# Regrouping of retention and sliding-window heads over PSUM banks, a zero-padded retention state, and revised waits in expert selection and the embedding step

A Trainium2 kernel in raw Bass, reviewed for correctness before it was run.

## The reference

~~~python
import jax, jax.numpy as jnp
from jax import lax
import numpy as np
D_MODEL = 1024
BATCH = 1
SEQ = 512
DEPTH = 1
HEAD_DIM = 64
RET_HEADS = 8
SWA_Q_HEADS = 8
SWA_KV_HEADS = 2
SWA_GROUP = SWA_Q_HEADS // SWA_KV_HEADS
RET_WIDTH = RET_HEADS * HEAD_DIM
SWA_Q_WIDTH = SWA_Q_HEADS * HEAD_DIM
SWA_KV_WIDTH = SWA_KV_HEADS * HEAD_DIM
MIX_WIDTH = RET_WIDTH + SWA_Q_WIDTH
IN_SPLITS = (RET_WIDTH, RET_WIDTH, RET_WIDTH, RET_WIDTH, SWA_Q_WIDTH, SWA_KV_WIDTH, SWA_KV_WIDTH)
IN_WIDTH = sum(IN_SPLITS)
RET_CHUNK = 128
ROPE_BASE = 10000.0
WINDOW = 128
SWA_BLOCK = 128
PEER_HEADS = 8
PEER_KEYS = 128
PEER_EXPERTS = PEER_KEYS * PEER_KEYS
PEER_QDIM = 256
PEER_HALF = PEER_QDIM // 2
PEER_TOPK = 16
PEER_TOKEN_BLOCK = 128
PLE_DIM = 256
EPS = 1e-6
kernel_name = "hybrid_retention_swa_peer_block"
def rmsnorm(x, g):
    xf = x.astype(jnp.float32)
    y = xf * lax.rsqrt(jnp.mean(xf * xf, axis=-1, keepdims=True) + EPS)
    return (y * g.astype(jnp.float32)).astype(x.dtype)
def head_layernorm(x):
    xf = x.astype(jnp.float32)
    mu = jnp.mean(xf, axis=-1, keepdims=True)
    xc = xf - mu
    var = jnp.mean(xc * xc, axis=-1, keepdims=True)
    return (xc * lax.rsqrt(var + EPS)).astype(x.dtype)
def rotary(x, pos):
    d = x.shape[-1]
    half = d // 2
    freqs = ROPE_BASE ** (-jnp.arange(half, dtype=jnp.float32) / half)
    ang = pos[:, None] * freqs[None, :]
    c = jnp.cos(ang)[None, :, None, :]
    s = jnp.sin(ang)[None, :, None, :]
    x1, x2 = x[..., :half], x[..., half:]
    out = jnp.concatenate([x1 * c - x2 * s, x1 * s + x2 * c], axis=-1)
    return out.astype(x.dtype)
def retention_chunkwise(q, k, v):
    B, S, H, d = q.shape
    C = RET_CHUNK
    NC = S // C
    gamma = 1.0 - jnp.exp2(-5.0 - jnp.arange(H, dtype=jnp.float32))
    log_g = jnp.log(gamma)
    k = k * (d ** -0.5)
    qc = q.reshape(B, NC, C, H, d)
    kc = k.reshape(B, NC, C, H, d)
    vc = v.reshape(B, NC, C, H, d)
    idx = jnp.arange(C)
    rel = idx[:, None] - idx[None, :]
    dec = jnp.where(rel[None] >= 0,
                    jnp.exp(log_g[:, None, None] * jnp.maximum(rel, 0)[None].astype(jnp.float32)),
                    0.0)
    att = jnp.einsum('bnihd,bnjhd->bnhij', qc, kc) * dec[None, None]
    o_intra = jnp.einsum('bnhij,bnjhe->bnihe', att, vc)
    w_k = jnp.exp(log_g[None, :] * (C - 1 - idx)[:, None].astype(jnp.float32))
    kv = jnp.einsum('bnjhd,jh,bnjhe->bnhde', kc, w_k, vc)
    chunk_decay = jnp.exp(log_g * C)
    def step(state, kv_n):
        return state * chunk_decay[None, :, None, None] + kv_n, state
    init = jnp.zeros((B, H, d, d), dtype=kv.dtype)
    _, prev = lax.scan(step, init, jnp.moveaxis(kv, 1, 0))
    prev = jnp.moveaxis(prev, 0, 1)
    w_q = jnp.exp(log_g[None, :] * (idx + 1)[:, None].astype(jnp.float32))
    o_cross = jnp.einsum('bnihd,bnhde->bnihe', qc, prev) * w_q[None, None, :, :, None]
    return (o_intra + o_cross).reshape(B, S, H, d)
def sliding_window_sink_attention(q, k, v, sinks):
    B, S, Hq, d = q.shape
    L = SWA_BLOCK
    NB = S // L
    qb = q.reshape(B, NB, L, SWA_KV_HEADS, SWA_GROUP, d)
    kb = k.reshape(B, NB, L, SWA_KV_HEADS, d)
    vb = v.reshape(B, NB, L, SWA_KV_HEADS, d)
    pad = ((0, 0), (1, 0), (0, 0), (0, 0), (0, 0))
    kcat = jnp.concatenate([jnp.pad(kb, pad)[:, :-1], kb], axis=2)
    vcat = jnp.concatenate([jnp.pad(vb, pad)[:, :-1], vb], axis=2)
    s = jnp.einsum('bnqhgd,bnkhd->bnhgqk', qb, kcat).astype(jnp.float32) * (d ** -0.5)
    qi = jnp.arange(L)[:, None]
    ki = jnp.arange(2 * L)[None, :]
    rel = qi + L - ki
    band = (rel >= 0) & (rel < WINDOW)
    mask = band[None] & ((jnp.arange(NB) > 0)[:, None, None] | (ki >= L)[None])
    s = jnp.where(mask[None, :, None, None], s, -jnp.inf)
    sink = sinks.astype(jnp.float32).reshape(SWA_KV_HEADS, SWA_GROUP)[None, None, :, :, None, None]
    m = jnp.maximum(jnp.max(s, axis=-1, keepdims=True), sink)
    e = jnp.exp(s - m)
    pr = e / (jnp.sum(e, axis=-1, keepdims=True) + jnp.exp(sink - m))
    o = jnp.einsum('bnhgqk,bnkhd->bnqhgd', pr.astype(v.dtype), vcat)
    return o.reshape(B, S, Hq * d)
def peer_ffn(h, w_query, sub_keys, emb_u, emb_v):
    B, S, D = h.shape
    q = (h @ w_query).reshape(B, S, PEER_HEADS, 2, PEER_HALF)
    sc = jnp.einsum('bshpc,pkc->bshpk', q, sub_keys).astype(jnp.float32)
    top_s, top_i = lax.top_k(sc, PEER_TOPK)
    cand_s = top_s[..., 0, :, None] + top_s[..., 1, None, :]
    cand_i = top_i[..., 0, :, None] * PEER_KEYS + top_i[..., 1, None, :]
    cand_s = cand_s.reshape(B, S, PEER_HEADS, PEER_TOPK * PEER_TOPK)
    cand_i = cand_i.reshape(B, S, PEER_HEADS, PEER_TOPK * PEER_TOPK)
    best_s, pos = lax.top_k(cand_s, PEER_TOPK)
    expert = jnp.take_along_axis(cand_i, pos, axis=-1)
    gate = jax.nn.softmax(best_s, axis=-1).astype(h.dtype)
    T = B * S
    nblk = T // PEER_TOKEN_BLOCK
    hb = h.reshape(nblk, PEER_TOKEN_BLOCK, D)
    eb = expert.reshape(nblk, PEER_TOKEN_BLOCK, PEER_HEADS, PEER_TOPK)
    gb = gate.reshape(nblk, PEER_TOKEN_BLOCK, PEER_HEADS, PEER_TOPK)
    def block(args):
        hx, ex, gx = args
        u = emb_u[ex]
        a = jnp.einsum('td,thkd->thk', hx, u)
        act = jax.nn.gelu(a, approximate=False) * gx
        vv = emb_v[ex]
        return jnp.einsum('thk,thkd->td', act, vv)
    y = lax.map(block, (hb, eb, gb))
    return y.reshape(B, S, D)
def setup_inputs(seed: int = 0) -> dict:
    key = jax.random.key(seed)
    ks = jax.random.split(key, 16)
    f32 = jnp.float32
    nrm = lambda k, shape, scale: jax.random.normal(k, shape, f32) * scale
    return {
        "x": nrm(ks[0], (BATCH, SEQ, D_MODEL), 1.0),
        "p": nrm(ks[1], (DEPTH, BATCH, SEQ, PLE_DIM), 1.0),
        "g_mix": 1.0 + nrm(ks[2], (DEPTH, D_MODEL), 0.02),
        "w_in": nrm(ks[3], (DEPTH, D_MODEL, IN_WIDTH), D_MODEL ** -0.5),
        "q_norm": 1.0 + nrm(ks[4], (DEPTH, HEAD_DIM), 0.02),
        "k_norm": 1.0 + nrm(ks[5], (DEPTH, HEAD_DIM), 0.02),
        "sinks": nrm(ks[6], (DEPTH, SWA_Q_HEADS), 0.5),
        "w_out": nrm(ks[7], (DEPTH, MIX_WIDTH, D_MODEL), MIX_WIDTH ** -0.5),
        "g_ffn": 1.0 + nrm(ks[8], (DEPTH, D_MODEL), 0.02),
        "peer_w_query": nrm(ks[9], (DEPTH, D_MODEL, PEER_HEADS * PEER_QDIM), D_MODEL ** -0.5),
        "peer_sub_keys": nrm(ks[10], (DEPTH, 2, PEER_KEYS, PEER_HALF), PEER_HALF ** -0.5),
        "peer_u": nrm(ks[11], (DEPTH, PEER_EXPERTS, D_MODEL), D_MODEL ** -0.5),
        "peer_v": nrm(ks[12], (DEPTH, PEER_EXPERTS, D_MODEL), 0.3),
        "g_ple": 1.0 + nrm(ks[13], (DEPTH, D_MODEL), 0.02),
        "w_ple_gate": nrm(ks[14], (DEPTH, D_MODEL, D_MODEL), D_MODEL ** -0.5),
        "w_ple_proj": nrm(ks[15], (DEPTH, PLE_DIM, D_MODEL), PLE_DIM ** -0.5),
    }
def reference(x, p, g_mix, w_in, q_norm, k_norm, sinks, w_out, g_ffn,
              peer_w_query, peer_sub_keys, peer_u, peer_v, g_ple, w_ple_gate, w_ple_proj):
    B, S, _ = x.shape
    pos = jnp.arange(S, dtype=jnp.float32)
    split_pts = list(np.cumsum(IN_SPLITS)[:-1])
    for i in range(DEPTH):
        h = rmsnorm(x, g_mix[i])
        proj = h @ w_in[i]
        rq, rk, rv, rg, sq, sk, sv = jnp.split(proj, split_pts, axis=-1)
        rq = rotary(rq.reshape(B, S, RET_HEADS, HEAD_DIM), pos)
        rk = rotary(rk.reshape(B, S, RET_HEADS, HEAD_DIM), pos)
        rv = rv.reshape(B, S, RET_HEADS, HEAD_DIM)
        ro = head_layernorm(retention_chunkwise(rq, rk, rv)).reshape(B, S, RET_WIDTH)
        ro = jax.nn.silu(rg) * ro.astype(rg.dtype)
        sq = rmsnorm(sq.reshape(B, S, SWA_Q_HEADS, HEAD_DIM), q_norm[i])
        sk = rmsnorm(sk.reshape(B, S, SWA_KV_HEADS, HEAD_DIM), k_norm[i])
        sv = sv.reshape(B, S, SWA_KV_HEADS, HEAD_DIM)
        so = sliding_window_sink_attention(sq, sk, sv, sinks[i])
        mixed = jnp.concatenate([ro, so.astype(ro.dtype)], axis=-1)
        x = x + mixed @ w_out[i]
        h = rmsnorm(x, g_ffn[i])
        x = x + peer_ffn(h, peer_w_query[i], peer_sub_keys[i], peer_u[i], peer_v[i]).astype(x.dtype)
        gate = jax.nn.sigmoid(rmsnorm(x, g_ple[i]) @ w_ple_gate[i])
        x = x + gate * (p[i] @ w_ple_proj[i])
    return x
_drawn_inputs = setup_inputs
def setup_inputs(seed=0):
    import zlib
    import numpy as np
    out = dict(_drawn_inputs(seed))
    spreads = {}
    factors = {'q_norm': 8.0, 'k_norm': 7.856, 'sinks': 64.0, 'g_ffn': 3.023, 'g_ple': 49.04}
    for name, (base, spread) in spreads.items():
        noise = np.random.default_rng([zlib.crc32(name.encode()), seed]).standard_normal(out[name].shape)
        drawn = base * np.exp(spread * noise) if base else spread * noise
        out[name] = __import__('jax').numpy.asarray(drawn.astype(out[name].dtype))
    for name, factor in factors.items():
        out[name] = (out[name] * factor).astype(out[name].dtype)
    return out
~~~

## The kernel before

This version failed with a data race:

~~~text
PsumBankConflict: PSUM bank conflict (core 0): PE WRITE(bank0) and the earlier PE WRITE(bank0) both use PSUM bank 0, partitions 0-31, and nothing orders them: the earlier instruction is PE instruction #857 and engine PE is only synchronized with PE instructions through #856. PSUM collision: two Tensor Engine matmuls from different row tiles (stationary operands at SBUF partitions 0 and 64, tiling mode 64x128) write the same PSUM bank quadrant (partitions 0-127 and 0-127) without ordering. The PE array runs different row tiles of one tiling mode concurrently; on trn2 this is NRT error 1004 (PSUM_COLLISION) at 4 or more fp32 columns per matmul and silently wrong sums at 1-2 columns. Order the two with a semaphore wait, or put them on different banks. (neuron-cc's scheduler fences such pairs, in a pass concourse does not run; Tile serializes the accesses to each PSUM bank.)
Prior Instruction I-754 :  PE Matmult out=[dt.float32@bank0_set:[[512, 128], [1, 128]]] in=[dt.float32@rqT_set:[[2048, 64], [1, 128]], dt.float32@rkT_set:[[2048, 64], [1, 128]]] start_tensor_calc=True stop_tensor_calc=True tile_size=(64, 128) tile_position=(0, 0) 
Current Instruction I-755 :  PE Matmult out=[dt.float32@bank0_set+128:[[512, 128], [1, 128]]] in=[dt.float32@rqT_set+131072:[[2048, 64], [1, 128]], dt.float32@rkT_set+131072:[[2048, 64], [1, 128]]] start_tensor_calc=True stop_tensor_calc=True tile_size=(64, 128) tile_position=(64, 0) 
~~~

Parts that the change does not touch are left out, as marked.

~~~python
from contextlib import ExitStack
import concourse.bass as bass
from concourse import mybir
F32 = mybir.dt.float32
F32R = mybir.dt.float32r
F16 = mybir.dt.float16
U32 = mybir.dt.uint32
I32 = mybir.dt.int32
ALU = mybir.AluOpType
ACT = mybir.ActivationFunctionType
AX = mybir.AxisListType
P = 128
D = 1024
SEQ = 512
TB = SEQ // P
KC = D // P
HD = 64
RH = 8
QH = 8
KVH = 2
RW = RH * HD
IN_W = 4 * RW + QH * HD + 2 * KVH * HD
RQ, RK, RV, RG, SQ, SK, SV = 0, RW, 2 * RW, 3 * RW, 4 * RW, 4 * RW + QH * HD, 4 * RW + (QH + KVH) * HD
IN_PANELS = 8
IN_PW = IN_W // IN_PANELS
BANK = 512
PH = 8
KEYS = 128
TOPK = 16
HALVES = 2 * PH
PICKS = PH * TOPK
TILES = KEYS
GROUP = 4
PLE = 256
EPS = 1e-6
NEG = -3.0e38
GATE_SCALE = 4096.0
TCH = 32
GST = 64
class Chain:
    def __init__(self, eng, sem):
        self.eng, self.sem, self.n, self.off = eng, sem, 0, 0
    def step(self, ins):
        ins.then_inc(self.sem, 1)
        self.n += 1
    def settle(self):
        self.eng.wait_ge(self.sem, self.off + self.n)
def split_product(pe, out, pairs):
    last = None
    for n, ((ah, al), (bh, bl)) in enumerate(pairs):
        pe.matmul(out, ah, bh, start=(n == 0), stop=False)
        pe.matmul(out, ah, bl, start=False, stop=False)
        last = pe.matmul(out, al, bh, start=False, stop=(n == len(pairs) - 1))
    return last
def to_transposed_parts(nc, sem, psum, tag, src, gain, hT_hi, hT_lo, ident, normalize):
    with ExitStack() as ctx:
        sumsq = ctx.enter_context(nc.sbuf_tensor(f"{tag}_sumsq", [P, TB], F32))
        mean = ctx.enter_context(nc.sbuf_tensor(f"{tag}_mean", [P, TB], F32))
        inv = ctx.enter_context(nc.sbuf_tensor(f"{tag}_inv", [P, TB], F32))
        rstd = ctx.enter_context(nc.sbuf_tensor(f"{tag}_rstd", [P, TB], F32))
        square = ctx.enter_context(nc.sbuf_tensor(f"{tag}_square", [P, D], F32))
        xn = ctx.enter_context(nc.sbuf_tensor(f"{tag}_xn", [P, TB, D], F32)) if normalize else src
# ... lines 63 to 81 left out
        def _(dve):
            if normalize:
                chain = Chain(dve, dve_steps)
                dve.wait_ge(sq_done, TB)
                chain.step(dve.tensor_scalar(mean[:, :], sumsq[:, :], 1.0 / D, EPS, ALU.mult, ALU.add))
# ... lines 87 to 89 left out
                for tb in range(TB):
                    dve.tensor_scalar(xn[:, tb, :], src[:, tb, :], rstd[:, tb:tb + 1], None,
                                      ALU.mult).then_inc(xn_done, 1)
            for kc in range(KC):
# ... lines 94 to 99 left out
        def _(pe):
            if normalize:
                pe.wait_ge(xn_done, TB)
            for kc in range(KC):
                for tb in range(TB):
                    last = pe.transpose(psum[kc][:, tb * P:(tb + 1) * P], xn[:, tb, kc * P:(kc + 1) * P],
                                        ident[:, :])
                last.then_inc(transposed, 1)
def project(nc, sem, psum, tag, panels, n_panels, width, chunks, hT_hi, hT_lo, evacuate, transposed=False):
    with ExitStack() as ctx:
        raw = [ctx.enter_context(nc.sbuf_tensor(f"{tag}_raw{i}", [P, chunks, width], F32)) for i in range(2)]
        w_hi = [ctx.enter_context(nc.sbuf_tensor(f"{tag}_whi{i}", [P, chunks, width], F32R)) for i in range(2)]
        w_lo = [ctx.enter_context(nc.sbuf_tensor(f"{tag}_wlo{i}", [P, chunks, width], F32R)) for i in range(2)]
# ... lines 113 to 150 left out
        def _(pe):
            with pe.Fori(0, n_pairs) as pair:
                for i in range(2):
                    pe.wait_ge(lo_done, pair * 2 + i + 3)
                    for u in range(units):
# ... lines 156 to 164 left out
                        last = split_product(pe, out, pairs)
                        last.then_inc(bank_full, 1)
                    pe.wait_ge(bank_full, pair * 2 * units + i * units + units)
                    pe.sem_inc(panel_used, 1)
# ... lines 169 to 176 left out
def hybrid_layer(nc, x, p_t, g_mix, w_in, q_norm, k_norm, sinks, w_out, g_ffn, w_query, keys_t, peer_u, peer_v,
                 g_ple, w_gate, w_ple, ident_c, cos_c, sin_c, decay_c, wq_c, wk_c, chunk_c, mask_c, out):
    gates_dram = nc.dram_tensor("gates", [TILES, P, SEQ], F32).ap()
    with ExitStack() as ctx:
        def sb(name, shape, dt=F32):
            return ctx.enter_context(nc.sbuf_tensor(name, shape, dt))
        def sem(name):
            return ctx.enter_context(nc.semaphore(name))
        psum = [ctx.enter_context(nc.psum_tensor(f"bank{i}", [P, BANK], F32)) for i in range(8)]
# ... lines 186 to 194 left out
        with ExitStack() as mixer:
            proj = mixer.enter_context(nc.sbuf_tensor("proj", [P, TB, IN_W], F32))
# ... lines 197 to 206 left out
        with ExitStack() as peer:
            picks = [peer.enter_context(nc.sbuf_tensor(n, [P, TB, PICKS], F32))
                     for n in ("pick_i1", "pick_i2", "pick_gate")]
            with ExitStack() as route:
                qT = route.enter_context(nc.sbuf_tensor("qT", [P, HALVES, SEQ], F32))
# ... lines 212 to 220 left out
def attention(nc, sem, psum, proj, ident, hT_hi, hT_lo, q_norm, k_norm, sinks,
              cos_c, sin_c, decay_c, wq_c, wk_c, chunk_c, mask_c):
    PAIRS = RH // 2
    with ExitStack() as ctx:
        def sb(name, shape, dt=F32):
            return ctx.enter_context(nc.sbuf_tensor(name, shape, dt))
# ... lines 227 to 242 left out
def prepare(nc, sem, psum, proj, ident, q_norm, k_norm, cos_c, sin_c, wq_c, wk_c,
            rqT, rkT, rqwT, sqT, skT, kw, small, loads):
    PAIRS = RH // 2
    NH = QH + KVH
    HALF = HD // 2
    with ExitStack() as ctx:
        def sb(name, shape, dt=F32):
            return ctx.enter_context(nc.sbuf_tensor(name, shape, dt))
# ... lines 251 to 273 left out
        def _(dve):
# ... lines 275 to 307 left out
            dve.sem_inc(norm_ready, 1)
            for pair in range(PAIRS):
                dve.wait_ge(tr_evac, pair + 1)
                chain.step(dve.tensor_tensor(rqwT[:, pair, :].rearrange("p (t i) -> p t i", t=TB),
                                             rqT[:, pair, :].rearrange("p (t i) -> p t i", t=TB),
                                             wq[:, pair, :].unsqueeze(1).broadcast_to([P, TB, P]), ALU.mult))
        jobs = []
        for part, dst in ((0, rqT), (1, rkT)):
            for pair in range(PAIRS):
                jobs.append((lambda tb, h=part * RH + 2 * pair: rot[:, tb, h:h + 2, :].rearrange("p h d -> p (h d)"),
                             dst[:, pair, :], None))
        for pair in range(PAIRS):
            jobs.append((lambda tb, c=SQ + pair * P: proj[:, tb, c:c + P], sqT[:, pair, :], qn))
        for g in range(KVH):
            jobs.append((lambda tb, g=g: skn[:, tb, g, :, :].rearrange("p w d -> p (w d)"), skT[:, g, :], kn))
        @block.tensor
        def _(pe):
            for n, (source, _, gain) in enumerate(jobs):
                if n == 0:
                    pe.wait_ge(rot_ready, 1)
                if n == 2 * PAIRS:
                    pe.wait_ge(norm_ready, 1)
                if n >= 8:
                    pe.wait_ge(tr_evac, n - 7)
                for tb in range(TB):
                    last = pe.transpose(psum[n % 8][:, tb * P:(tb + 1) * P], source(tb), ident[:, :])
                last.then_inc(tr_full, 1)
        @block.scalar
        def _(act):
            act.wait_ge(inv_ready, 1)
            act.activation(rstd, inv, ACT.Sqrt).then_inc(rstd_ready, 1)
            for n, (_, dst, gain) in enumerate(jobs):
                act.wait_ge(tr_full, n + 1)
                if n == 0:
                    act.wait_ge(loaded, 16 * len(all_loads))
                act.activation(dst, psum[n % 8][:, :], ACT.Copy,
                               scale=gain[:, 0:1] if gain is not None else 1.0).then_inc(tr_evac, 1)
def retention(nc, sem, psum, proj, rqT, rkT, rqwT, kw, decay, chunk, mixed):
    PAIRS = RH // 2
    HH = RH // 2
    with ExitStack() as ctx:
        def sb(name, shape, dt=F32):
            return ctx.enter_context(nc.sbuf_tensor(name, shape, dt))
        attn = sb("attn", [P, RH, P])
        state = sb("state", [P, PAIRS, HD])
        ret = sb("ret", [P, TB, RH, HD])
        sq = sb("ret_sq", [P, TB, RH, HD])
        gate = sb("ret_gate", [P, TB, RW])
        stats = sb("ret_stats", [P, 5, TB * RH])
        score_full, attn_done, out_full, kv_full = sem("score_full"), sem("attn_done"), sem("out_full"), sem("kv_full")
        state_done, out_copied, steps = sem("state_done"), sem("out_copied"), sem("ret_steps")
        silu_done, inv_done, root_done = sem("silu_done"), sem("ret_inv"), sem("ret_root")
        block = ctx.enter_context(nc.Block())
        def half(h):
            return slice((h % 2) * HD, (h % 2 + 1) * HD)
        @block.tensor
        def _(pe):
            for n in range(TB):
                t = slice(n * P, (n + 1) * P)
                for b in range(2):
                    if n:
                        pe.wait_ge(attn_done, 2 * (n - 1) + b + 1)
                    for h in range(b * HH, (b + 1) * HH):
                        last = pe.matmul(psum[b][:, (h % HH) * P:(h % HH + 1) * P], rkT[half(h), h // 2, t],
                                         rqT[half(h), h // 2, t], start=True, stop=True)
                    last.then_inc(score_full, 1)
                if n < TB - 1:
                    if n:
                        pe.wait_ge(state_done, n)
                    for pair in range(PAIRS):
                        last = pe.matmul(psum[2][:, pair * P:(pair + 1) * P], kw[:, n, pair * P:(pair + 1) * P],
                                         proj[:, n, RV + pair * P:RV + (pair + 1) * P], start=True, stop=True)
                    last.then_inc(kv_full, 1)
                if n >= 2:
                    pe.wait_ge(out_copied, n - 1)
                pe.wait_ge(attn_done, 2 * n + 2)
                if n:
                    pe.wait_ge(state_done, n)
                for h in range(RH):
                    o = psum[4 + n % 2][:, h * HD:(h + 1) * HD]
                    last = pe.matmul(o, attn[:, h, :], proj[:, n, RV + h * HD:RV + (h + 1) * HD],
                                     start=True, stop=(n == 0))
                    if n:
                        last = pe.matmul(o, rqwT[half(h), h // 2, t], state[half(h), h // 2, :],
                                         start=False, stop=True)
                last.then_inc(out_full, 1)
        @block.vector
        def _(dve):
            chain = Chain(dve, steps)
            for n in range(TB):
                for b in range(2):
                    dve.wait_ge(score_full, 2 * n + b + 1)
                    if n:
                        dve.wait_ge(out_full, n)
                    dve.tensor_tensor(attn[:, b * HH:(b + 1) * HH, :].rearrange("p h i -> p (h i)"), psum[b][:, :],
                                      decay[:, b * HH:(b + 1) * HH, :].rearrange("p h i -> p (h i)"),
                                      ALU.mult).then_inc(attn_done, 1)
                if n < TB - 1:
                    dve.wait_ge(kv_full, n + 1)
                    if n:
                        dve.wait_ge(out_full, n + 1)
                    for par in range(2):
                        rows = slice(par * HD, (par + 1) * HD)
                        kv = psum[2][rows, :].rearrange("p (a c) -> p a c", a=PAIRS)[:, :, par * HD:(par + 1) * HD]
                        if n:
                            for pair in range(PAIRS):
                                last = dve.scalar_tensor_tensor(
                                    out=state[rows, pair, :], in0=state[rows, pair, :], scalar=chunk[rows, pair:pair + 1],
                                    in1=kv[:, pair, :], op0=ALU.mult, op1=ALU.add)
                                chain.step(last)
                        else:
                            chain.step(dve.tensor_copy(state[rows, :, :], kv))
                    chain.settle()
                    dve.sem_inc(state_done, 1)
            total, mean, ssq, var, inv = (stats[:, i, :].rearrange("p (t h) -> p t h", t=TB) for i in range(5))
            dve.wait_ge(out_copied, TB)
            def flat(a):
                return a.rearrange("p t h -> p (t h)")
            r3 = ret[:, :, :, :].rearrange("p t h d -> p (t h) d")
            s3 = sq[:, :, :, :].rearrange("p t h d -> p (t h) d")
            chain.step(dve.tensor_reduce(flat(total), r3, AX.X, ALU.add))
            chain.settle()
            chain.step(dve.tensor_scalar(flat(mean), flat(total), 1.0 / HD, None, ALU.mult))
            chain.settle()
            chain.step(dve.tensor_tensor(r3, r3, flat(mean).unsqueeze(2).broadcast_to([P, TB * RH, HD]), ALU.subtract))
# ... lines 433 to 447 left out
        def _(act):
            for n in range(TB):
                act.wait_ge(out_full, n + 1)
                act.activation(ret[:, n, :, :].rearrange("p h d -> p (h d)"), psum[4 + n % 2][:, :],
                               ACT.Copy).then_inc(out_copied, 1)
            act.activation(gate[:, :, :], proj[:, :, RG:SQ], ACT.Silu).then_inc(silu_done, 1)
            act.wait_ge(inv_done, 1)
            act.activation(stats[:, 0, :], stats[:, 4, :], ACT.Sqrt).then_inc(root_done, 1)
def sliding_window(nc, sem, psum, proj, sqT, skT, ident, mask, sink, mixed):
    SCALE = float(HD) ** -0.5
    with ExitStack() as ctx:
        def sb(name, shape, dt=F32):
            return ctx.enter_context(nc.sbuf_tensor(name, shape, dt))
        masked = sb("masked", [P, QH, 2 * P])
        prob = sb("prob", [P, QH, 2 * P])
        probT = sb("probT", [P, QH, 2, P])
        st = sb("swa_stats", [P, 8, QH])
        top, m, negm, sink_gap, sink_e, row_sum, den, rden = (st[:, i, :] for i in range(8))
        s_full, s_read, negm_ready, exp_done = sem("s_full"), sem("s_read"), sem("negm_ready"), sem("exp_done")
        pt_full, pt_copied, o_full, o_done, steps = (sem("pt_full"), sem("pt_copied"), sem("o_full"),
                                                     sem("o_done"), sem("swa_steps"))
        block = ctx.enter_context(nc.Block())
        blocks_of = [1] + [2] * (TB - 1)
        pt_banks = [0]
        for n in range(TB):
            pt_banks.append(pt_banks[-1] + 2 * blocks_of[n])
        @block.tensor
        def _(pe):
            for n in range(TB):
                nb = blocks_of[n]
                for b in range(4):
                    if n:
                        pe.wait_ge(s_read, 4 * (n - 1) + b + 1)
                    for h in (2 * b, 2 * b + 1):
                        half = slice((h % 2) * HD, (h % 2 + 1) * HD)
                        last = pe.matmul(psum[b][:, (h % 2) * 256:(h % 2) * 256 + nb * P],
                                         sqT[half, h // 2, n * P:(n + 1) * P],
                                         skT[half, h // (QH // KVH), (n + 1 - nb) * P:(n + 1) * P],
                                         start=True, stop=True)
                    last.then_inc(s_full, 1)
                done = pt_banks[n]
                for q in range(2 * nb):
                    if done + q >= 2:
                        pe.wait_ge(pt_copied, done + q - 1)
                    for k in range(4):
                        h, kb = (4 * q + k) // nb, (4 * q + k) % nb
                        pe.wait_ge(exp_done, QH * n + h + 1)
                        last = pe.transpose(psum[4 + (done + q) % 2][:, k * P:(k + 1) * P],
                                            prob[:, h, kb * P:(kb + 1) * P], ident[:, :])
                    last.then_inc(pt_full, 1)
                pe.wait_ge(pt_copied, pt_banks[n + 1])
                if n >= 1:
                    pe.wait_ge(o_done, n)
                for h in range(QH):
                    for kb in range(nb):
                        vb = n + 1 - nb + kb
                        vc = SV + (h // (QH // KVH)) * HD
                        last = pe.matmul(psum[6][:, h * HD:(h + 1) * HD], probT[:, h, kb, :],
                                         proj[:, vb, vc:vc + HD], start=(kb == 0), stop=(kb == nb - 1))
                last.then_inc(o_full, 1)
        @block.vector
        def _(dve):
            chain = Chain(dve, steps)
            for n in range(TB):
                nb = blocks_of[n]
                if n:
                    dve.wait_ge(exp_done, QH * n)
                for b in range(4):
                    dve.wait_ge(s_full, 4 * n + b + 1)
                    dve.tensor_tensor(masked[:, 2 * b:2 * b + 2, 0:nb * P],
                                      psum[b][:, :].rearrange("p (h k) -> p h k", h=2)[:, :, 0:nb * P],
                                      mask[:, 2 * P - nb * P:2 * P].unsqueeze(1).broadcast_to([P, 2, nb * P]),
                                      ALU.add).then_inc(s_read, 1)
                dve.wait_ge(s_read, 4 * n + 4)
                chain.step(dve.tensor_reduce(top, masked[:, :, 0:nb * P], AX.X, ALU.max))
                chain.settle()
                chain.step(dve.scalar_tensor_tensor(out=m, in0=top, scalar=SCALE, in1=sink[:, :],
                                                    op0=ALU.mult, op1=ALU.max))
                chain.settle()
                chain.step(dve.tensor_scalar(negm, m, -1.0, None, ALU.mult))
                chain.step(dve.tensor_tensor(sink_gap, sink[:, :], m, ALU.subtract))
                chain.settle()
# ... lines 530 to 540 left out
        def _(act):
            for n in range(TB):
                nb = blocks_of[n]
                act.wait_ge(negm_ready, n + 1)
                act.activation(sink_e, sink_gap, ACT.Exp)
                for h in range(QH):
                    act.activation(prob[:, h, 0:nb * P], masked[:, h, 0:nb * P], ACT.Exp, bias=negm[:, h:h + 1],
                                   scale=SCALE, accum_out=row_sum[:, h:h + 1]).then_inc(exp_done, 1)
                flat = probT[:, :, 0:nb, :]
                for q in range(2 * nb):
                    act.wait_ge(pt_full, pt_banks[n] + q + 1)
                    if n and q == 0:
                        act.wait_ge(o_full, n)
                    heads = 4 // nb
                    act.activation(flat[:, q * heads:(q + 1) * heads, :, :],
                                   psum[4 + (pt_banks[n] + q) % 2][:, :].rearrange("p (h k i) -> p h k i", h=heads, k=nb),
                                   ACT.Copy).then_inc(pt_copied, 1)
def choose_experts(nc, sem, psum, qT, keys_t, picks):
    pick_i1, pick_i2, pick_gate = picks
    with ExitStack() as ctx:
        def sb(name, shape, dt=F32):
            return ctx.enter_context(nc.sbuf_tensor(name, shape, dt))
# ... lines 563 to 577 left out
        total, inv = sb("gate_total", [P, PH]), sb("gate_inv", [P, PH])
        loaded, iota_done, sc_full, sc_free = sem("keys_loaded"), sem("iota_done"), sem("sc_full"), sem("sc_free")
        gap_ready, exp_ready, steps = sem("gap_ready"), sem("exp_ready"), sem("topk_steps")
        block = ctx.enter_context(nc.Block())
        @block.sync
# ... lines 583 to 585 left out
        def _(pool):
            pool.iota(iota_i[:, :], pattern=[[1, TOPK]], base=0, channel_multiplier=0).then_inc(iota_done, 1)
        @block.tensor
        def _(pe):
            pe.wait_ge(loaded, 16)
            for tb in range(TB):
                if tb:
                    pe.wait_ge(sc_free, tb)
                for hp in range(HALVES):
                    last = pe.matmul(psum[hp // 4][:, (hp % 4) * KEYS:(hp % 4 + 1) * KEYS],
                                     qT[:, hp, tb * P:(tb + 1) * P], keys[:, hp % 2, :], start=True, stop=True)
                last.then_inc(sc_full, 1)
        @block.scalar
        def _(act):
            act.preload_act_table(ACT.Exp)
            with act.Fori(0, TB) as tb:
                act.wait_ge(gap_ready, tb + 1)
                act.activation(expd[:, :, :], gap[:, :, :], ACT.Exp).then_inc(exp_ready, 1)
        @block.vector
        def _(dve):
            chain = Chain(dve, steps)
            def score(hp):
                return psum[hp // 4][:, (hp % 4) * KEYS:(hp % 4 + 1) * KEYS]
            dve.wait_ge(iota_done, 1)
            chain.step(dve.tensor_copy(iota[:, :], iota_i[:, :]))
            chain.settle()
            PER_BLOCK = 5 * HALVES + 2 + 5 * PH + 2 * 5 + 3
            base = chain.n
            with dve.Fori(0, TB) as tb:
                chain.off = tb * PER_BLOCK
                dve.wait_ge(sc_full, tb + 1)
                for hp in range(HALVES):
                    chain.step(dve.max(top_s[:, hp, 0:8], score(hp)))
                chain.settle()
                for hp in range(HALVES):
                    chain.step(dve.max_index(top_i[:, hp, 0:8], top_s[:, hp, 0:8], score(hp)))
                for hp in range(HALVES):
                    chain.step(dve.match_replace(rest[:, hp, :], top_s[:, hp, 0:8], score(hp), NEG))
                chain.settle()
                dve.sem_inc(sc_free, 1)
                for hp in range(HALVES):
                    chain.step(dve.max(top_s[:, hp, 8:16], rest[:, hp, :]))
                chain.settle()
# ... lines 629 to 654 left out
                p2 = pos[:, :, :].rearrange("p h k -> p (h k)")
                chain.step(dve.tensor_scalar(pos_ab[:, 0, :], p2, 4, None, ALU.logical_shift_right))
                chain.step(dve.tensor_scalar(pos_ab[:, 1, :], p2, TOPK - 1, None, ALU.bitwise_and))
                chain.settle()
                for half in range(2):
                    chain.step(dve.tensor_copy(pos_f[:, half, :], pos_ab[:, half, :]))
                chain.settle()
                f4 = top_f[:, :, :].rearrange("p (h two) k -> p h two k", two=2)
                for half in range(2):
                    chain.step(dve.tensor_tensor(hit[half][:, :, :],
                                                 pos_f[:, half, :].unsqueeze(2).broadcast_to([P, PICKS, TOPK]),
                                                 iota[:, :].unsqueeze(1).broadcast_to([P, PICKS, TOPK]), ALU.is_equal))
# ... lines 667 to 685 left out
def spread_gates(nc, sem, psum, picks, ident, gates_dram):
    CH = SEQ // TCH
    QUADS = TCH // 4
    with ExitStack() as ctx:
        def sb(name, shape, dt=F32):
            return ctx.enter_context(nc.sbuf_tensor(name, shape, dt))
# ... lines 692 to 704 left out
        def _(pool):
            pool.iota(iota_i[:, :, :], pattern=[[1, KEYS], [0, 4]], base=0, channel_multiplier=0)\
                .then_inc(iota_done, 1)
        @block.vector
        def _(dve):
            dve.wait_ge(iota_done, 1)
            dve.tensor_copy(iota[:, :, :], iota_i[:, :, :]).then_inc(cols_done, 1)
            for n, dst in enumerate((i1T, i2T, gT_hi)):
# ... lines 713 to 719 left out
            dve.sem_inc(hots_used, 2)
            def rows(t0, src):
                return src[:, bass.ds(t0, TCH)].rearrange("p (q f) -> p q f", f=4).unsqueeze(2)\
                    .broadcast_to([P, QUADS, KEYS, 4])
            keys_row = iota[:, :, :].unsqueeze(1).broadcast_to([P, QUADS, KEYS, 4])
            with dve.Fori(0, CH // 2) as pair:
                for b in range(2):
                    t0 = (pair * 2 + b) * TCH
                    done = (pair * 2 + b) * 4
                    dve.wait_ge(hots_used, pair * 2 + b + 1)
                    dve.tensor_tensor(hot1[b][:, :, :, :], rows(t0, i1T), keys_row, ALU.is_equal).then_inc(steps, 1)
                    dve.tensor_tensor(hot2[:, :, :, :], rows(t0, i2T), keys_row, ALU.is_equal).then_inc(steps, 1)
                    dve.wait_ge(steps, done + 2)
                    dve.tensor_tensor(hot2_hi[b][:, :, :, :], hot2[:, :, :, :], rows(t0, gT_hi),
                                      ALU.mult).then_inc(steps, 1)
                    dve.tensor_tensor(hot2_lo[b][:, :, :, :], hot2[:, :, :, :], rows(t0, gT_lo),
                                      ALU.mult).then_inc(steps, 1)
                    dve.wait_ge(steps, done + 4)
                    dve.sem_inc(hots_ready, 1)
        @block.tensor
        def _(pe):
            for n, src in enumerate(picks):
                for tb in range(TB):
                    last = pe.transpose(psum[n][:, tb * P:(tb + 1) * P], src[:, tb, :], ident[:, :])
                last.then_inc(turned, 1)
            pe.wait_ge(cols_done, 5)
            with pe.Fori(0, CH // 2) as pair:
                for b in range(2):
                    pe.wait_ge(hots_ready, pair * 2 + b + 1)
                    for q in range(QUADS):
                        bank = psum[q % 8]
                        pe.wait_ge(quad_free, (pair * 2 + b) * QUADS + q + 1)
                        for f in range(4):
                            out = bank[:, f * KEYS:(f + 1) * KEYS]
                            pe.matmul(out, hot1[b][:, q, :, f], hot2_hi[b][:, q, :, f], start=True, stop=False)
                            last = pe.matmul(out, hot1[b][:, q, :, f], hot2_lo[b][:, q, :, f], start=False, stop=True)
                        last.then_inc(quad_full, 1)
                    pe.wait_ge(quad_full, (pair * 2 + b) * QUADS + QUADS)
                    pe.sem_inc(hots_used, 1)
# ... lines 759 to 784 left out
def evaluate_experts(nc, sem, psum, res, hT_hi, hT_lo, peer_u, peer_v, gates_dram):
    G = GROUP
    RING = 2 * G
    NG = TILES // G
    OUTS = TB * D // BANK
    A_BANKS, Y_BANKS = 2, 4
    with ExitStack() as ctx:
        def sb(name, shape, dt=F32):
            return ctx.enter_context(nc.sbuf_tensor(name, shape, dt))
# ... lines 794 to 809 left out
        def count(m, c, per=1):
            return m * (RING * per) + c * per if c or not isinstance(m, int) or m else 0
        def reached(eng, semaphore, value):
            if not isinstance(value, int) or value > 0:
                eng.wait_ge(semaphore, value)
        def landed(m, c):
            return m * (RING // 2 * 16) + (c // 2 + 1) * 16
        @block.sync
        def _(sp):
# ... lines 819 to 832 left out
            with sp.Fori(0, TILES // RING - 1) as dg:
                for c in range(RING):
                    load(dg, RING + c)
        def slots(eng, front, back):
            front(0, 0)
            for c in range(1, RING):
# ... lines 839 to 924 left out
def add_embedding(nc, sem, psum, res, hT_hi, hT_lo, p_t, w_gate, w_ple, out):
    PC = PLE // P
    with ExitStack() as ctx:
        def sb(name, shape, dt=F32):
            return ctx.enter_context(nc.sbuf_tensor(name, shape, dt))
# ... lines 930 to 935 left out
        loaded = [sem(f"ple_loaded{i}") for i in range(4)]
        hi_done, lo_done, bank_full, sig_done, mult_done, sum_done, stored = (
            sem("ple_hi"), sem("ple_lo"), sem("ple_full"), sem("sig_done"), sem("mult_done"), sem("sum_done"),
            sem("out_stored"))
        splits = [(p_raw, p_hi, p_lo), (e_raw, e_hi, e_lo), (g_raw[0], g_hi[0], g_lo[0]), (g_raw[1], g_hi[1], g_lo[1])]
# ... lines 941 to 944 left out
        def _(sp):
            for n, (raw, _, _) in enumerate(splits):
                sp.dma_start(raw[:, :, :], sources[n]).then_inc(loaded[n], 16)
            for n, (i, tb) in enumerate(units):
                sp.wait_ge(sum_done, n + 1)
                sp.dma_start(out[tb * P:(tb + 1) * P, i * BANK:(i + 1) * BANK],
                             res[:, tb, i * BANK:(i + 1) * BANK]).then_inc(stored, 16)
            sp.wait_ge(stored, 16 * len(units))
        @block.scalar
        def _(act):
            for n, (raw, hi, _) in enumerate(splits):
                act.wait_ge(loaded[n], 16)
                act.activation(hi[:, :, :], raw[:, :, :], ACT.Copy).then_inc(hi_done, 1)
            for n in range(len(units)):
                act.wait_ge(bank_full, n + 1)
                if n >= 4:
                    act.wait_ge(mult_done, n - 3)
                act.activation(sig[n % 4][:, :], psum[n % 4][:, :], ACT.Sigmoid).then_inc(sig_done, 1)
        @block.vector
        def _(dve):
            for n, (raw, hi, lo) in enumerate(splits):
                dve.wait_ge(hi_done, n + 1)
                dve.tensor_tensor(lo[:, :, :], raw[:, :, :], hi[:, :, :].bitcast(F32), ALU.subtract)\
                   .then_inc(lo_done, 1)
            for n, (i, tb) in enumerate(units):
                dve.wait_ge(sig_done, n + 1)
                dve.tensor_tensor(sig[n % 4][:, :], psum[4 + n % 4][:, :], sig[n % 4][:, :], ALU.mult)\
                   .then_inc(mult_done, 1)
                dve.wait_ge(mult_done, n + 1)
                at = res[:, tb, i * BANK:(i + 1) * BANK]
                dve.tensor_tensor(at, at, sig[n % 4][:, :], ALU.add).then_inc(sum_done, 1)
        @block.tensor
        def _(pe):
            for n, (i, tb) in enumerate(units):
# ... lines 979 to 981 left out
                if n >= 4:
                    pe.wait_ge(mult_done, n - 3)
                split_product(pe, psum[4 + n % 4][:, :],
                              [((p_hi[:, c, t], p_lo[:, c, t]),
# ... lines 986 to 990 left out
def kernel(x, p, g_mix, w_in, q_norm, k_norm, sinks, w_out, g_ffn,
           peer_w_query, peer_sub_keys, peer_u, peer_v, g_ple, w_ple_gate, w_ple_proj):
    import numpy as np
    import concourse.bacc as bacc
    from concourse.bass_utils import run_bass_kernel_spmd
    def panels(w, chunks, n, width):
        return np.asarray(w).reshape(chunks, P, n, width).transpose(2, 1, 0, 3)
    def column(g):
        return np.asarray(g).reshape(KC, P).T
    heads = np.arange(RH)
    gamma = 1.0 - np.exp2(-5.0 - heads)
    idx = np.arange(P)
    rel = idx[None, :] - idx[:, None]
    decay = np.where(rel[:, None, :] >= 0, gamma[None, :, None] ** np.maximum(rel, 0)[:, None, :], 0.0) * HD ** -0.5
    wq = np.repeat(gamma[:, None] ** (idx + 1)[None, :], HD, axis=0).reshape(RH // 2, P, P).transpose(1, 0, 2)
    wk = gamma[None, :] ** (P - 1 - idx)[:, None] * HD ** -0.5
    chunk = np.repeat(gamma ** P, HD).reshape(RH // 2, P).T
    half = HD // 2
    freqs = (np.float32(10000.0) ** (-np.arange(half, dtype=np.float32) / np.float32(half))).astype(np.float32)
    ang = np.arange(SEQ, dtype=np.float32)[:, None] * freqs[None, :]
    cos, sin = (f(ang).reshape(TB, P, half).transpose(1, 0, 2) for f in (np.cos, np.sin))
    back = idx[:, None] + P - np.arange(2 * P)[None, :]
    mask = np.where((back >= 0) & (back < P), 0.0, -1.0e30)
    arrays = {
        "x": np.asarray(x)[0], "p_t": np.asarray(p)[0, 0].T.reshape(PLE // P, P, SEQ).transpose(1, 0, 2),
        "g_mix": column(g_mix), "w_in": panels(w_in, KC, IN_PANELS, IN_PW),
        "q_norm": np.tile(np.asarray(q_norm)[0], 2)[:, None], "k_norm": np.tile(np.asarray(k_norm)[0], 2)[:, None],
        "sinks": np.broadcast_to(np.asarray(sinks)[0], (P, QH)), "w_out": panels(w_out, KC, 2, BANK),
        "g_ffn": column(g_ffn), "w_query": panels(peer_w_query, KC, 4, BANK),
        "keys_t": np.asarray(peer_sub_keys)[0].transpose(2, 0, 1),
        "peer_u": np.asarray(peer_u)[0].reshape(KEYS, KEYS, KC, P).transpose(1, 3, 2, 0),
        "peer_v": np.asarray(peer_v)[0].reshape(KEYS, KEYS, D).transpose(1, 0, 2),
        "g_ple": column(g_ple), "w_gate": panels(w_ple_gate, KC, 2, BANK),
        "w_ple": np.asarray(w_ple_proj).reshape(PLE // P, P, D).transpose(1, 0, 2),
        "ident_c": np.eye(P, dtype=np.float32),
        "cos_c": cos, "sin_c": sin, "decay_c": decay.astype(np.float32), "wq_c": wq.astype(np.float32),
        "wk_c": wk.astype(np.float32), "chunk_c": chunk.astype(np.float32), "mask_c": mask.astype(np.float32),
    }
    arrays = {n: np.ascontiguousarray(a) for n, a in arrays.items()}
    nc = bacc.Bacc("TRN2", target_bir_lowering=False, num_devices=1)
    args = {n: nc.dram_tensor(n, a.shape, mybir.dt.from_np(a.dtype), kind="ExternalInput").ap()
            for n, a in arrays.items()}
    out = nc.dram_tensor("out", (SEQ, D), F32, kind="ExternalOutput").ap()
    hybrid_layer(nc, out=out, **args)
    r = run_bass_kernel_spmd(nc, [arrays], core_ids=[0])
    return np.asarray(r.results[0]["out"]).reshape(1, SEQ, D)
~~~

## The change

The score matmuls of retention and sliding-window attention are regrouped so that each PSUM bank only receives heads of one parity, that is, one 64-row tile of the PE array. The retention state is stored zero-padded per head parity, so its cross-chunk product becomes a full 128-row matmul in the same tiling as the intra-chunk product it accumulates onto. The decay table, the attention index and the masked-score slice follow the new head order. The expert-selection chain gains an extra wait on a semaphore already reached, and the sigmoid buffers of the embedding step are released only after the final add has read them.

~~~diff
--- before.py
+++ after.py
@@ -37,14 +37,16 @@
 GATE_SCALE = 4096.0
 TCH = 32
 GST = 64
 class Chain:
-    def __init__(self, eng, sem):
-        self.eng, self.sem, self.n, self.off = eng, sem, 0, 0
+    def __init__(self, eng, sem, reached=None):
+        self.eng, self.sem, self.reached, self.n, self.off = eng, sem, reached, 0, 0
     def step(self, ins):
         ins.then_inc(self.sem, 1)
         self.n += 1
     def settle(self):
+        if self.reached is not None:
+            self.eng.wait_ge(self.reached, 1)
         self.eng.wait_ge(self.sem, self.off + self.n)
 def split_product(pe, out, pairs):
     last = None
     for n, ((ah, al), (bh, bl)) in enumerate(pairs):
@@ -348,9 +350,9 @@
     with ExitStack() as ctx:
         def sb(name, shape, dt=F32):
             return ctx.enter_context(nc.sbuf_tensor(name, shape, dt))
         attn = sb("attn", [P, RH, P])
-        state = sb("state", [P, PAIRS, HD])
+        state = sb("state", [P, PAIRS, 2, HD])
         ret = sb("ret", [P, TB, RH, HD])
         sq = sb("ret_sq", [P, TB, RH, HD])
         gate = sb("ret_gate", [P, TB, RW])
         stats = sb("ret_stats", [P, 5, TB * RH])
@@ -366,11 +368,11 @@
                 t = slice(n * P, (n + 1) * P)
                 for b in range(2):
                     if n:
                         pe.wait_ge(attn_done, 2 * (n - 1) + b + 1)
-                    for h in range(b * HH, (b + 1) * HH):
-                        last = pe.matmul(psum[b][:, (h % HH) * P:(h % HH + 1) * P], rkT[half(h), h // 2, t],
-                                         rqT[half(h), h // 2, t], start=True, stop=True)
+                    for pair in range(PAIRS):
+                        last = pe.matmul(psum[b][:, pair * P:(pair + 1) * P], rkT[half(b), pair, t],
+                                         rqT[half(b), pair, t], start=True, stop=True)
                     last.then_inc(score_full, 1)
                 if n < TB - 1:
                     if n:
                         pe.wait_ge(state_done, n)
@@ -384,17 +386,19 @@
                 if n:
                     pe.wait_ge(state_done, n)
                 for h in range(RH):
                     o = psum[4 + n % 2][:, h * HD:(h + 1) * HD]
-                    last = pe.matmul(o, attn[:, h, :], proj[:, n, RV + h * HD:RV + (h + 1) * HD],
+                    last = pe.matmul(o, attn[:, h % 2 * PAIRS + h // 2, :], proj[:, n, RV + h * HD:RV + (h + 1) * HD],
                                      start=True, stop=(n == 0))
                     if n:
-                        last = pe.matmul(o, rqwT[half(h), h // 2, t], state[half(h), h // 2, :],
+                        last = pe.matmul(o, rqwT[:, h // 2, t], state[:, h // 2, h % 2, :],
                                          start=False, stop=True)
                 last.then_inc(out_full, 1)
         @block.vector
         def _(dve):
             chain = Chain(dve, steps)
+            chain.step(dve.memset(state[:, :, :, :], 0.0))
+            chain.settle()
             for n in range(TB):
                 for b in range(2):
                     dve.wait_ge(score_full, 2 * n + b + 1)
                     if n:
@@ -411,13 +415,13 @@
                         kv = psum[2][rows, :].rearrange("p (a c) -> p a c", a=PAIRS)[:, :, par * HD:(par + 1) * HD]
                         if n:
                             for pair in range(PAIRS):
                                 last = dve.scalar_tensor_tensor(
-                                    out=state[rows, pair, :], in0=state[rows, pair, :], scalar=chunk[rows, pair:pair + 1],
+                                    out=state[rows, pair, par, :], in0=state[rows, pair, par, :], scalar=chunk[rows, pair:pair + 1],
                                     in1=kv[:, pair, :], op0=ALU.mult, op1=ALU.add)
                                 chain.step(last)
                         else:
-                            chain.step(dve.tensor_copy(state[rows, :, :], kv))
+                            chain.step(dve.tensor_copy(state[rows, :, par, :], kv))
                     chain.settle()
                     dve.sem_inc(state_done, 1)
             total, mean, ssq, var, inv = (stats[:, i, :].rearrange("p (t h) -> p t h", t=TB) for i in range(5))
             dve.wait_ge(out_copied, TB)
@@ -477,11 +481,12 @@
                 nb = blocks_of[n]
                 for b in range(4):
                     if n:
                         pe.wait_ge(s_read, 4 * (n - 1) + b + 1)
-                    for h in (2 * b, 2 * b + 1):
+                    for i in range(2):
+                        h = b // 2 * 4 + b % 2 + 2 * i
                         half = slice((h % 2) * HD, (h % 2 + 1) * HD)
-                        last = pe.matmul(psum[b][:, (h % 2) * 256:(h % 2) * 256 + nb * P],
+                        last = pe.matmul(psum[b][:, i * 256:i * 256 + nb * P],
                                          sqT[half, h // 2, n * P:(n + 1) * P],
                                          skT[half, h // (QH // KVH), (n + 1 - nb) * P:(n + 1) * P],
                                          start=True, stop=True)
                     last.then_inc(s_full, 1)
@@ -513,9 +518,10 @@
                 if n:
                     dve.wait_ge(exp_done, QH * n)
                 for b in range(4):
                     dve.wait_ge(s_full, 4 * n + b + 1)
-                    dve.tensor_tensor(masked[:, 2 * b:2 * b + 2, 0:nb * P],
+                    h0 = b // 2 * 4 + b % 2
+                    dve.tensor_tensor(masked[:, h0:h0 + 3:2, 0:nb * P],
                                       psum[b][:, :].rearrange("p (h k) -> p h k", h=2)[:, :, 0:nb * P],
                                       mask[:, 2 * P - nb * P:2 * P].unsqueeze(1).broadcast_to([P, 2, nb * P]),
                                       ALU.add).then_inc(s_read, 1)
                 dve.wait_ge(s_read, 4 * n + 4)
@@ -602,9 +608,9 @@
                 act.wait_ge(gap_ready, tb + 1)
                 act.activation(expd[:, :, :], gap[:, :, :], ACT.Exp).then_inc(exp_ready, 1)
         @block.vector
         def _(dve):
-            chain = Chain(dve, steps)
+            chain = Chain(dve, steps, iota_done)
             def score(hp):
                 return psum[hp // 4][:, (hp % 4) * KEYS:(hp % 4 + 1) * KEYS]
             dve.wait_ge(iota_done, 1)
             chain.step(dve.tensor_copy(iota[:, :], iota_i[:, :]))
@@ -612,8 +618,9 @@
             PER_BLOCK = 5 * HALVES + 2 + 5 * PH + 2 * 5 + 3
             base = chain.n
             with dve.Fori(0, TB) as tb:
                 chain.off = tb * PER_BLOCK
+                dve.wait_ge(iota_done, 1)
                 dve.wait_ge(sc_full, tb + 1)
                 for hp in range(HALVES):
                     chain.step(dve.max(top_s[:, hp, 0:8], score(hp)))
                 chain.settle()
@@ -957,9 +964,9 @@
                 act.activation(hi[:, :, :], raw[:, :, :], ACT.Copy).then_inc(hi_done, 1)
             for n in range(len(units)):
                 act.wait_ge(bank_full, n + 1)
                 if n >= 4:
-                    act.wait_ge(mult_done, n - 3)
+                    act.wait_ge(sum_done, n - 3)
                 act.activation(sig[n % 4][:, :], psum[n % 4][:, :], ACT.Sigmoid).then_inc(sig_done, 1)
         @block.vector
         def _(dve):
             for n, (raw, hi, lo) in enumerate(splits):
@@ -1022,9 +1029,9 @@
         "peer_v": np.asarray(peer_v)[0].reshape(KEYS, KEYS, D).transpose(1, 0, 2),
         "g_ple": column(g_ple), "w_gate": panels(w_ple_gate, KC, 2, BANK),
         "w_ple": np.asarray(w_ple_proj).reshape(PLE // P, P, D).transpose(1, 0, 2),
         "ident_c": np.eye(P, dtype=np.float32),
-        "cos_c": cos, "sin_c": sin, "decay_c": decay.astype(np.float32), "wq_c": wq.astype(np.float32),
+        "cos_c": cos, "sin_c": sin, "decay_c": decay[:, [0, 2, 4, 6, 1, 3, 5, 7]].astype(np.float32), "wq_c": wq.astype(np.float32),
         "wk_c": wk.astype(np.float32), "chunk_c": chunk.astype(np.float32), "mask_c": mask.astype(np.float32),
     }
     arrays = {n: np.ascontiguousarray(a) for n, a in arrays.items()}
     nc = bacc.Bacc("TRN2", target_bir_lowering=False, num_devices=1)
~~~

## The check

The check is the build for the chip, then a run in the instruction-level simulator with its race detector on. The run must end, and the outputs must be finite and agree with the reference within bounds. The ways it can end:

A. it passes
B. a data race: two accesses to the same memory (SBUF, PSUM or DRAM) that nothing orders, a PSUM bank conflict among them
C. a semaphore race: a wait that different increments can meet, or an increment or clear that is not ordered with a wait and can change what the wait sees
D. deadlock or hang: instructions wait on each other for ever, whether the build finds the cycle, the simulator stops, or the run times out
E. NaN or inf turns up in an output or on the way
F. wrong values: finite, but they differ from the reference by more than the check allows
G. a read of memory that was never written or still holds another tile's data, or an access out of bounds
H. the build refuses the kernel: no space, an operand or instruction that the hardware rules do not allow, or a check of the builder such as low-precision accumulation
I. the chip stops the program with an error

## The review, before the run

**Row tiles per bank.** The reported conflict was two 64-row tiles writing bank 0.
- Retention now uses `rkT[half(b), pair, t]` into `psum[b]`: bank 0 sees only rows 0-63, bank 1 only rows 64-127, on every trip.
- `psum[2]` takes full 128-row `kw` products.
- `psum[4 + n % 2]` formerly mixed a 128-row `attn` product with 64-row state products. Both now contract 128 rows.
- In sliding window, `h = b // 2 * 4 + b % 2 + 2 * i` gives banks {0,2}, {1,3}, {4,6}, {5,7}, one parity each. Banks 4-6 hold full-height transposes and products.
- The other visible matmuls contract 128 rows.
- Across phases, the old run already wrote bank 0 with a 64-row tile after full-height transposes in the preceding block, with no complaint.

**Head order.** `psum[b]` column block `pair` is head 2·pair+b and lands in `attn` slot 4b+pair. The reader uses `h % 2 * PAIRS + h // 2`, the same slot. `decay[:, [0, 2, 4, 6, 1, 3, 5, 7]]` matches and is made contiguous afterwards. `wq`, `wk`, `chunk` and `ret` keep natural order, as do their readers.

**Padded state.** `[P, PAIRS, 2, HD]` is zeroed by DVE, and `chain.settle()` waits for that before the first copy. Only `state[rows, pair, par, :]` is written afterwards, so the opposite half stays zero. `rqwT[:, h // 2, t]` against `state[:, h // 2, h % 2, :]` therefore adds exact zeros for the other head. No unwritten bytes are read.

**State ordering.** PE waits `state_done >= n`. DVE waits `out_full >= n + 1` before updating a state that PE has read. The extra memset step is counted in `chain.n`.

**Accumulation.** Each head's start and accumulate pair completes before the next head's start clears the bank's written bits, so finished data survives (the Trainium skill, "PSUM — Partial Sum Buffer").

**Score buffers.** `attn_done` (2 per chunk) gates bank reuse at `2 * (n - 1) + b + 1`. `out_full >= n` gates the `attn` overwrite. PE and DVE form no cycle: scores, kv, attn, out, state update.

**Sliding window.** `masked[:, h0:h0 + 3:2, ...]` selects h0 and h0+2. The largest end is 8 of 8, so it stays in bounds. It matches PSUM blocks i=0,1 for both nb=1 and nb=2. `s_read` still counts 4 per block. `exp_done >= QH * n` protects `masked`. `pt_copied` and `o_done` protect banks 4-6. The stepped slice is the only new indexing form, a small build risk.

**Expert selection.** `iota_done` receives one increment and is never cleared in the code shown, so the added `wait_ge(self.reached, 1)` calls are always satisfiable. They add no `steps` increment, so `PER_BLOCK` (135) stays consistent. Their purpose is unclear, but they cannot block or misorder anything.

**Embedding step.** ACT overwrites `sig[n % 4]` after `sum_done >= n - 3`, so add n-4 has finished reading. The previous wait on `mult_done` left that read open. DVE at n-4 needs only `sig_done >= n - 3`, so there is no deadlock. `psum[4 + n % 4]` is still released by `mult_done`.

**Numerics.** Adding zeros and permuting heads does not alter the formula. The hi/lo split products are untouched.

**Least trust.** The old run stopped in retention, so later phases were not reached in that run. The expert ring is mostly unseen. `landed(m, c)` counts `(c // 2 + 1) * 16`, which suggests several ring slots share a DMA semaphore. If two such loads were in flight together, the wait could be met by mixed increments (the Trainium skill, "DMA: Bandwidth & Descriptors"). Separate `ple_loaded{i}` semaphores elsewhere suggest the author knows the rule. The `quad_free` and `gates_dram` traffic in the gate spread is likewise only partly visible. Nothing visible there contradicts itself.

Chances: A 0.62, B 0.15, C 0.07, D 0.03, E 0.01, F 0.06, G 0.02, H 0.03, I 0.01.

Forecast: A.

## The result

The version passed the check.

## Why

The earlier run decides the central point. It stopped in retention on two score matmuls: both wrote bank 0, one with its stationary operand at SBUF partition 0 and one at partition 64, and nothing ordered them. The message names two remedies: "Order the two with a semaphore wait, or put them on different banks." The change takes the second.

**Retention scores.** `rkT[half(b), pair, t]` gives bank 0 only rows 0-63 and bank 1 only rows 64-127, on all four trips. Later trips wait for `attn_done` at `2 * (n - 1) + b + 1`, so the vector engine has read the bank before it is rewritten.

**Head order.** Column block `pair` of bank b is head 2·pair+b, which lands in `attn` slot 4·b+pair. The reader uses `h % 2 * PAIRS + h // 2`; head 5, for example, reads slot 4+2=6. The decay list puts 5 at position 6 as well. With the old decay order, slot 1 would hold head 2's scores times head 1's decay: finite, wrong values.

**Retention output.** The state product used 64-row operands at either half, accumulating into the bank of a 128-row product. It now contracts all 128 rows against `state[:, h // 2, h % 2, :]`. This is exact only while the other head's half is zero. The memset makes it so, and the first copy and the updates write only index `par` of their own `rows`. Without the memset, PE would read halves of `state` that nothing had written as part of that tensor: the simulator's NaN fill, or bytes left by an earlier tensor. `chain.settle()` puts the memset before the first copy. Later updates wait for `out_full` at n+1, after PE has read the state, and PE waits for `state_done` at n before the next read.

**Sliding window.** `h = b // 2 * 4 + b % 2 + 2 * i` gives the banks heads {0,2}, {1,3}, {4,6} and {5,7}. The drain uses `masked[:, h0:h0 + 3:2, 0:nb * P]`, the same heads in the same order. Keeping the old slice `2 * b:2 * b + 2` would have put head 2's scores in head 1's place. There are still four `s_read` increments per trip.

**Embedding.** The add of unit n-4 reads `sig[n % 4]` after its multiply. The old wait on `mult_done` left that read unordered with the scalar engine's next write. `sum_done` at n-3 covers it. For that add the vector engine waits on its own `mult_done` and on `sig_done` at n-3, which the scalar engine has issued earlier, so the new wait closes no cycle.

**Expert selection.** The added waits ask for one increment, which the pool engine's iota gives. They add nothing to `steps`, so `PER_BLOCK` stays at 5·16+2+40+10+3 = 135.

The evidence does not settle which of the fixes beyond the retention scores and their head order were needed. The first run stopped before sliding window, expert selection and embedding. Whether the old sliding-window banks, the old output banks, the missing `iota_done` waits or the old `sig` wait would each have been reported was not run.

## On a chip

No chip run is shown. The Trainium skill, "ScalarE: Activation LUTs", gives measured table errors for Exp and Sqrt on trn2. By the code, the normalisation and the sliding-window softmax pass through those functions before a discrete top-16 choice of experts, so whether close scores rank the same way on a chip stays open.

## The review in hindsight

The forecast was right. The deciding step was listing, for each bank, which half of the array writes it: "bank 0 sees only rows 0-63, bank 1 only rows 64-127, on every trip", then the same for the sliding-window banks and for `psum[4 + n % 2]`. It then followed the permutation through its other users, the `attn` index, the decay table and the `masked` slice, where a half-finished reordering would have shown as wrong values.

It also used the earlier run well: bank 0 had taken full-height transposes in the preceding block before the reported pair, and the report named only that pair.

The extra `iota_done` waits were left as "Their purpose is unclear". That is fair, since no run shown isolates them. The place it trusted least, the expert ring, is untouched by the change, and the doubt about `landed` was stated as a doubt only.

## What to carry to other kernels

When matmuls contract fewer than 128 rows, list for each PSUM bank the start partition of every stationary operand that writes it. Two different row tiles of one tiling mode may not write the same PSUM bank quadrant without ordering: put them on separate banks, or order the later one after the earlier, for example with a wait that covers the earlier matmul or an explicit drain. When the cure is to reorder heads, follow the new order through every table, index and slice that shares it. When it is to pad with zeros, check that the zeros are written and waited for, and that later updates leave them alone.
